# A change to a kernel

A Trainium2 kernel in raw Bass. Each change is traced through the code before it is run; then its result is given, and at the end why.

## The inputs

From the reference program:

~~~python
D_MODEL = 1024
BATCH = 1
SEQ = 512
DEPTH = 1
HEAD_DIM = 64
DIFF_HEADS = 4
DIFF_VDIM = 2 * HEAD_DIM
DIFF_WIDTH = DIFF_HEADS * DIFF_VDIM
DIL_HEADS = 4
DIL_WIDTH = DIL_HEADS * HEAD_DIM
DIL_WINDOWS = (128, 512, 2048)
DIL_DILATIONS = (1, 4, 16)
DIL_NKEYS = DIL_WINDOWS[0] // DIL_DILATIONS[0] + 1
MEM_HEADS = 4
MEM_WIDTH = MEM_HEADS * HEAD_DIM
N_MEM = 256
D_MIX = DIFF_WIDTH + DIL_WIDTH + MEM_WIDTH
C_DIFF_Q = 0
C_DIFF_K = C_DIFF_Q + DIFF_WIDTH
C_DIFF_V = C_DIFF_K + DIFF_WIDTH
C_DIL_Q = C_DIFF_V + DIFF_WIDTH
C_DIL_K = C_DIL_Q + DIL_WIDTH
C_DIL_V = C_DIL_K + DIL_WIDTH
C_MEM_Q = C_DIL_V + DIL_WIDTH
D_IN = C_MEM_Q + MEM_WIDTH
Q_BLOCK = 128
DIL_Q_BLOCK = 64
N_EXPERTS = 32
TOP_K = 4
D_FF = D_MODEL
SWIGLU_ALPHA = 1.702
SWIGLU_LIMIT = 7.0
MOE_BLOCK = 256
NORM_EPS = 1e-5
kernel_name = "hymba_diff_dilated_mem_moe_block"
_drawn_inputs = setup_inputs
def setup_inputs(seed: int = 0) -> dict:
    key = jax.random.key(seed)
    ks = jax.random.split(key, 18)
    f32 = jnp.float32
    def nrm(k, shape, scale):
        return jax.random.normal(k, shape, f32) * scale
    return {
        "x": nrm(ks[0], (BATCH, SEQ, D_MODEL), 1.0),
        "mem": nrm(ks[1], (BATCH, N_MEM, D_MODEL), 1.0),
        "attn_norm_g": 1.0 + nrm(ks[2], (DEPTH, D_MODEL), 0.02),
        "mem_norm_g": 1.0 + nrm(ks[3], (DEPTH, D_MODEL), 0.02),
        "w_in": nrm(ks[4], (DEPTH, D_MODEL, D_IN), D_MODEL ** -0.5),
        "diff_lambda_qk": nrm(ks[5], (DEPTH, 4, HEAD_DIM), 0.1),
        "diff_subln_g": 1.0 + nrm(ks[6], (DEPTH, DIFF_VDIM), 0.02),
        "w_mem_kv": nrm(ks[7], (DEPTH, D_MODEL, 2 * MEM_WIDTH), D_MODEL ** -0.5),
        "w_out": nrm(ks[8], (DEPTH, D_MIX, D_MODEL), D_MIX ** -0.5),
        "ffn_norm_g": 1.0 + nrm(ks[9], (DEPTH, D_MODEL), 0.02),
        "w_router": nrm(ks[10], (DEPTH, D_MODEL, N_EXPERTS), D_MODEL ** -0.5),
        "b_router": nrm(ks[11], (DEPTH, N_EXPERTS), 0.01),
        "w_gate_up": nrm(ks[12], (DEPTH, N_EXPERTS, D_MODEL, 2 * D_FF), D_MODEL ** -0.5),
        "b_gate_up": nrm(ks[13], (DEPTH, N_EXPERTS, 2 * D_FF), 0.01),
        "w_down": nrm(ks[14], (DEPTH, N_EXPERTS, D_FF, D_MODEL), D_FF ** -0.5),
        "b_down": nrm(ks[15], (DEPTH, N_EXPERTS, D_MODEL), 0.01),
        "final_norm_g": 1.0 + nrm(ks[16], (D_MODEL,), 0.02),
    }
def setup_inputs(seed=0):
    import zlib
    import numpy as np
    out = dict(_drawn_inputs(seed))
    spreads = {}
    factors = {'mem_norm_g': 6.366,
     'b_gate_up': 23.871,
     'b_down': 27.567,
     'final_norm_g': 8.171,
     'diff_lambda_qk': 3.029,
     'diff_subln_g': 6.07,
     'ffn_norm_g': 3.053,
     'b_router': 4.22}
    for name, (base, spread) in spreads.items():
        noise = np.random.default_rng([zlib.crc32(name.encode()), seed]).standard_normal(out[name].shape)
        drawn = base * np.exp(spread * noise) if base else spread * noise
        out[name] = __import__('jax').numpy.asarray(drawn.astype(out[name].dtype))
    for name, factor in factors.items():
        out[name] = (out[name] * factor).astype(out[name].dtype)
    return out
~~~

## The kernel

This version passes the check below. Parts that the changes do not touch are left out, as marked.

~~~python
import math
from contextlib import ExitStack
import numpy as np
import concourse.bass as bass
from concourse import mybir
F32 = mybir.dt.float32
F32R = mybir.dt.float32r
I32 = mybir.dt.int32
U32 = mybir.dt.uint32
ALU = mybir.AluOpType
ACT = mybir.ActivationFunctionType
AX_X = mybir.AxisListType.X
P = 128
D = 1024
KT = D // P
S = 512
NT = S // P
MEM = 256
DH = 64
HEADS = 4
DIL = ((128, 1), (512, 4), (2048, 16))
E = 32
TOPK = 4
FF = 1024
LIMIT = 7.0
ALPHA = 1.702
SIG_LIMIT = 1.0 / (1.0 + math.exp(-ALPHA * LIMIT))
EPS = 1e-5
LAM_INIT = 0.8 - 0.6 * math.exp(-0.3 * 0)
# ... lines 30 to 32 left out
HALF = KT // 2 * UC
PHASE_A_UNITS = 8
MAX_BLOCKS = 48
MAX_LOOPS = 46
NO_ROW = 2 * TOPK * S
C_IDENT, C_TRI, C_ONES, C_IOTA = 0, P, 2 * P, 3 * P
C_TOK = 4 * P
C_ROWMOD = C_TOK + NT
C_FIRST = C_ROWMOD + 1
N_CONST = C_FIRST + 2 * NT
# ... lines 43 to 73 left out
def hymba_layer(nc, x, mem, attn_norm_g, mem_norm_g, w_in, diff_lambda_qk, diff_subln_g, w_mem_kv,
# ... lines 75 to 79 left out
    h_dram = nc.dram_tensor("normed_rows", (S, D), F32).ap()
# ... lines 81 to 89 left out
    with ExitStack() as ctx:
        def sb(name, shape, dt):
            return ctx.enter_context(nc.sbuf_tensor(name, shape, dt))
        def sem(name):
            return ctx.enter_context(nc.semaphore(name))
        raw = sb("raw", [P, 6, HALF], F32)
        w_hi = sb("w_hi", [P, 4, HALF], F32R)
        w_lo = sb("w_lo", [P, 4, HALF], F32R)
        R = sb("turned", [P, 2 * KT * S], F32R)
        F = sb("arena", [P, 15360], F32)
        cst = sb("cst", [P, N_CONST], F32)
        gains = sb("gains", [P, 3 * KT + 1], F32)
        stat = sb("stat", [P, 8, 8], F32)
        nrm = sb("nrm", [P, 4, 16], F32)
        lamw = sb("lamw", [P, 8], F32)
        gu_psum = ctx.enter_context(nc.psum_tensor("gu_bank", [P, 4 * 512], F32))
        psum = [gu_psum[:, i * 512:(i + 1) * 512] for i in range(4)]
        turn_psum = ctx.enter_context(nc.psum_tensor("turn_bank", [P, 2 * 512], F32))
        psum += [turn_psum[:, i * 512:(i + 1) * 512] for i in range(2)]
        end_psum = ctx.enter_context(nc.psum_tensor("bank", [P, 2 * 512], F32))
# ... lines 110 to 113 left out
        rank_psum, count_psum = psum[4][:, 0:NT * E], psum[5][:, 0:E]
        first_psum, tab_psum = psum[6][:, 0:2], psum[5][:, 0:2 * MAX_BLOCKS]
        exp_psum = psum[5][:, 2 * MAX_BLOCKS:3 * MAX_BLOCKS]
        pair_turn = turn_psum[:, :].rearrange("p (j s) -> p j s", j=2)
        ident = cst[:, C_IDENT:C_IDENT + P]
        tri = cst[:, C_TRI:C_TRI + P]
        ones = cst[:, C_ONES:C_ONES + P]
        iota = cst[:, C_IOTA:C_IOTA + P]
        g_attn, g_mem, g_ffn = (gains[:, i * KT:(i + 1) * KT] for i in range(3))
# ... lines 123 to 128 stand in the diff
            if half == 15:
                return R[:, 0:HALF], R[:, KT * S:KT * S + HALF]
            slot = half - 11 if 12 <= half < 15 else half % 4
            return w_hi[:, slot, :], w_lo[:, slot, :]
        xr = F[:, 0:4096].rearrange("p (t d) -> p t d", t=NT)
        x1 = [F[:, d0:d0 + D] for d0 in (2 * D, 3 * D, 0, D)]
# ... lines 135 to 137 left out
        gain_rows = F[0:3 * KT + 1, 14592:14592 + P]
        qk = F[:, 0:7168].rearrange("p (i s) -> p i s", i=14)
        dil_v = F[:, 7168:8192].rearrange("p (t n) -> p t n", t=NT)
        mem_v = F[:, 8192:8704].rearrange("p (t n) -> p t n", t=2)
# ... lines 142 to 146 left out
        xn = F[:, 4096:8192].rearrange("p (t d) -> p t d", t=NT)
        hT = raw[:, 4, :].rearrange("p (i k s) -> p i k s", i=2, k=KT)
        g_row = F[:, 12288:13312]
# ... lines 150 to 167 left out
        chosen_sum = small(2 * E).rearrange("p (i e) -> p i e", i=2)
        first_key = small(NT)
        chosen = small(NT * E).rearrange("p (t e) -> p t e", t=NT)
# ... lines 171 to 183 left out
        first_hot = F[:, 8192:8704].rearrange("p (t s) -> p t s", t=NT)
# ... lines 185 to 188 left out
        end_turned, past_end = F[0:E, 15008:15009], F[0:E, 15016:15016 + MAX_BLOCKS]
# ... lines 190 to 196 left out
        idx_gather = F[:, 15000:15001].bitcast(I32)
# ... lines 198 to 203 left out
        h_row = F[:, 4096:5120]
# ... lines 205 to 212 left out
        hx, lx = (R[:, i * D:(i + 1) * D].rearrange("p (k s) -> p k s", k=KT) for i in (0, 1))
        ha, la = (R[:, i * D:(i + 1) * D].rearrange("p (k s) -> p k s", k=KT) for i in (2, 3))
        bias = R[:, 4 * D:5 * D]
        pick = R[:, 7 * D:7 * D + P]
        gains_turned, gains_ready = sem("gains_turned"), sem("gains_ready")
# ... lines 218 to 220 left out
        hi_ready, lo_ready, half_used = sem("hi_ready"), sem("lo_ready"), sem("half_used")
        dve_seq = sem("dve_seq")
        squares = sem("squares")
        normed = sem("normed")
        turn_in, turn_hi, turn_lo = sem("turn_in"), sem("turn_hi"), sem("turn_lo")
        proj_in, proj_out = sem("proj_in"), sem("proj_out")
        lam_dots, lam_exp, lam_ready = sem("lam_dots"), sem("lam_exp"), sem("lam_ready")
        sc_ready, max_done, exp_done, prob_ready = (
            sem(n) for n in ("sc_ready", "max_done", "exp_done", "prob_ready"))
        pt_in, pt_out, mix_lo, pv_done, out_done, rows_normed = (
            sem(n) for n in ("pt_in", "pt_out", "mix_lo", "pv_done", "out_done", "rows_normed"))
        x_again, wo_in, wo_done = [sem(f"x_again{i}") for i in range(2)], sem("wo_in"), sem("wo_done")
        rows_out = sem("rows_out")
# ... lines 234 to 241 stand in the diff
        bias_in_s, bias_ready = sem("bias_in_s"), sem("bias_ready")
        idx_ready, h_in, y_sent = (sem(n) for n in ("idx_ready", "h_in", "y_sent"))
        xtp_done, xhi_ready, xlo_ready = sem("xtp_done"), sem("xhi_ready"), sem("xlo_ready")
        atp_done, ahi_ready, alo_ready = sem("atp_done"), sem("ahi_ready"), sem("alo_ready")
        pick_ready = sem("pick_ready")
        map_ready, map_in, map_out, part_in, part_added = (
            sem(n) for n in ("map_ready", "map_in", "map_out", "part_in", "part_added"))
# ... lines 249 to 251 left out
        gf_in, fin_sum, fin_out, tail_go = sem("gf_in"), sem("fin_sum"), sem("fin_out"), sem("tail_go")
# ... lines 253 to 264 left out
        STEPS = len(tasks) + LAG_V
# ... lines 266 to 279 left out
        N_DENSE = 13
# ... lines 281 to 302 left out
        LAST_PV = STEPS - 3
# ... lines 304 to 334 left out
        GU, DN = KT, KT // 2
# ... lines 336 to 339 left out
        def _(sp):
            sp.dma_start(mr, mem_rows).then_inc(mem_in, 16)
            sp.dma_start(cst[:, :], const).then_inc(const_in, 16)
            for i, g in enumerate((attn_norm_g, mem_norm_g, ffn_norm_g)):
                sp.dma_start(gain_rows[i * KT:(i + 1) * KT, :], g.rearrange("o (k p) -> (o k) p", p=P)).then_inc(gains_in, 16)
            sp.dma_start(gain_rows[3 * KT:, :], diff_subln_g).then_inc(gains_in, 16)
            def first_phase(half):
                u, k0 = (half // 2, half % 2 * (KT // 2)) if half < 12 else out_halves[half - 12]
# ... lines 348 to 356 stand in the diff
                if half == 3:
                    sp.dma_start(pos, postab.rearrange("h p u -> p h u")).then_inc(pos_in, 16)
            sp.wait_ge(sc_ready, N_DIFF)
            sp.dma_start(F[:, 2 * D:4 * D].rearrange("p (t d) -> p t d", t=2), x_rows[:, 0:2, :]).then_inc(x_again[0], 16)
            sp.wait_ge(pt_in, turned[("mix", 0, NT - 1)] + 1)
            sp.dma_start(F[:, 0:2 * D].rearrange("p (t d) -> p t d", t=2), x_rows[:, 2:4, :]).then_inc(x_again[1], 16)
            def gate_up(e, k, i, free=None):
                if free is not None:
                    sp.wait_ge(lo_ready, free)
                sp.dma_start(raw[:, i % 6, :].rearrange("p (e n) -> p e n", e=1),
                             gu_dram[bass.ds(e, 1), :, k, :]
                             .rearrange("e p n -> p e n")).then_inc(raw_in[i % 6], 16)
# ... lines 369 to 373 left out
            for k in range(4):
                gate_up(0, k, k, 13 + k)
            sp.wait_ge(mix_lo, 2 * NT)
# ... lines 377 to 383 stand in the diff
            sp.wait_ge(lg_in, NT)
            gate_up(0, 4, 4)
            sp.wait_ge(exp_ready, 1)
            loops = sp.value_load(loops_i[0:1, :], min_val=E - 1, max_val=MAX_LOOPS)
# ... lines 388 to 420 left out
        def _(pool):
# ... lines 422 to 425 left out
            pool.wait_ge(max_done, real[("dil", 1, NT - 1)] + 1)
# ... lines 427 to 437 stand in the diff
                    pool.dma_start(bias_in[r0:r0 + E, :].rearrange("e (c n) -> e c n", c=2),
                                   b_gate_up[0].rearrange("e (c g n) -> g e c n", c=2, g=2)[g]).then_inc(bias_in_s, 16)
            pool.wait_ge(exp_ready, 1)
            loops = pool.value_load(loops_i[0:1, :], min_val=E - 1, max_val=MAX_LOOPS)
            def gather(column, n):
                n = n if isinstance(n, int) else pool.snap(n)
                pool.tensor_copy(idx_gather, tok_i[:, column]).then_inc(idx_ready, 1)
                pool.wait_ge(idx_ready, n)
                pool.sem_inc(gather_go, 1)
# ... lines 447 to 453 stand in the diff
                pool.dma_start(b_dn[t * E:(t + 1) * E, :], b_down[0]).then_inc(gf_in, 16)
            pool.tensor_copy(idx_scatter, y_row_i[:, bass.ds(loops, 1)]).then_inc(idx_ready, 1)
            pool.wait_ge(idx_ready, 2)
            pool.wait_ge(row_zero, 2)
            pool.indirect_dma_start(y_dram, bass.IndirectOffsetOnAxis(idx_scatter, 0), y_row, None,
                                    bounds_check=TOPK * S - 1, oob_is_err=False).then_inc(y_sent, 16)
            def scatter(b, n_idx):
                copied, rows, sent = pool.snap(n_idx), pool.snap(b + 2), pool.snap(b * 16 + 32)
# ... lines 462 to 466 left out
                pool.indirect_dma_start(y_dram, bass.IndirectOffsetOnAxis(idx_scatter, 0), y_row, None,
                                        bounds_check=TOPK * S - 1, oob_is_err=False).then_inc(y_sent, 16)
            with pool.Fori(1, loops) as b:
                pool.wait_ge(xtp_done, b + 1)
                gather(bass.ds(b + 1, 1), b * 2 + 1)
# ... lines 472 to 484 stand in the diff
            def hi_a(half):
                hi(half, split_home(half)[0], raw[:, half % 4, :], raw_in[half % 4], 16 * (half // 4 + 1))
            def turned_half(t, q, src):
                a.wait_ge(ht_in, 2 * t + q + 1)
                if t >= 2:
                    a.wait_ge(lg_in, t - 1)
                a.activation(hT[:, t % 2, 4 * q:4 * q + 4, :], src.rearrange("p (k s) -> p k s", k=4),
                             ACT.Copy).then_inc(ht_act, 1)
# ... lines 493 to 497 left out
            def hi_m(i, b=None):
                half, value = 16 + i, raw_value(i)
                hi(half if b is None else (b - 1) * 12 + half, w_hi[:, half % 4, :], raw[:, i % 6, :],
                   raw_in[i % 6], value if b is None else (b - 1) * 32 + value)
            def mean_square(src, col):
                a.activation(junk, src, ACT.Square, scale=1.0 / math.sqrt(D),
                             accum_out=nrm[:, 0, col:col + 1]).then_inc(squares, 1)
            a.wait_ge(mem_in, 16)
            for t in range(2):
                if t:
# ... lines 508 to 540 stand in the diff
            for n in range(4, N_DENSE):
                if n % 4 == 0:
                    hi_a(n // 2 + 2)
                    hi_a(n // 2 + 3)
                proj_evac(n, *dsts[n - 4])
            for i in range(STEPS):
# ... lines 547 to 591 left out
                if i in SPLIT_HI:
                    if SPLIT_HI[i] < 16:
                        hi_a(SPLIT_HI[i])
                    else:
                        hi_m(SPLIT_HI[i] - 16)
            square_rows(2, slice(0, D), 2, X1_DONE[2])
# ... lines 598 to 612 stand in the diff
                a.activation(into[:, 4 * q:4 * q + 4, :],
                             psum[6 + q][:, :].rearrange("p (k s) -> p k s", k=4), ACT.Copy).then_inc(ahi_ready, 1)
            def sigmoid(n):
                a.wait_ge(prod_ready, n)
                a.activation(sig_t, gu_psum[:, :].rearrange("p (i two) -> p two i", two=2)[:, 0, :], ACT.Sigmoid,
                             scale=ALPHA).then_inc(sig_ready, 1)
            def y_out(used, column, sent, bank=4):
                a.wait_ge(half_used, used)
                a.wait_ge(y_sent, sent)
                for c in range(2):
                    ins = a.activation(y_row[:, c * 512:(c + 1) * 512], psum[bank + c][:, :], ACT.Copy,
                                       scale=gate_t[:, column])
# ... lines 625 to 639 stand in the diff
                a.activation(y_row[:, c * 512:(c + 1) * 512], cst[:, 0:512], ACT.Copy, scale=0.0).then_inc(row_zero, 1)
            a.wait_ge(exp_ready, 1)
            loops = a.value_load(loops_i[0:1, :], min_val=E - 1, max_val=MAX_LOOPS)
# ... lines 643 to 681 left out
        def _(v):
            seq = [0]
            def link(ins):
                seq[0] += 1
                ins.then_inc(dve_seq, 1)
                v.wait_ge(dve_seq, seq[0])
# ... lines 688 to 701 left out
            def lo(half, home, raw_ap):
                v.wait_ge(hi_ready, half + 1)
                v.tensor_tensor(home[1], raw_ap, home[0].bitcast(F32), ALU.subtract).then_inc(lo_ready, 1)
            def lo_a(half):
                lo(half, split_home(half), raw[:, half % 4, :])
            def lo_m(i, b=None):
# ... lines 708 to 727 stand in the diff
                link(v.tensor_tensor_reduce(lam_in[:, 2 * j, :], lam_in[:, 2 * j, :], lam_in[:, 2 * j + 1, :],
                                            1.0, 0.0, ALU.mult, ALU.add, lamw[:, j:j + 1]))
            v.tensor_copy(lamw[:, 6:8], lamw[:, 0:2]).then_inc(lam_dots, 1)
            v.wait_ge(squares, 2 + NT)
# ... lines 732 to 748 stand in the diff
                r = real[t]
# ... lines 750 to 812 left out
            def turned_half(t, src):
                v.wait_ge(ht_in, 2 * t + 2)
                if t >= 2:
                    v.wait_ge(lg_in, t - 1)
                v.tensor_copy(hT[:, t % 2, 4:8, :], src.rearrange("p (k s) -> p k s", k=4)).then_inc(ht_dve, 1)
# ... lines 818 to 823 left out
            def choose_experts(t0, t1):
                n = t1 - t0
                link(v.tensor_copy(top_f[:, t0:t1, :], top_i[:, t0:t1, :]))
# ... lines 827 to 834 stand in the diff
                if (k, c) == (0, 0) and t % 2 == 0:
# ... lines 836 to 838 left out
                v.tensor_tensor(half_row, psum[BANK["out", j]], half_row, ALU.add).then_inc(wo_done, 1)
            for i in range(ALL_STEPS):
# ... lines 841 to 849 left out
                if i == LAST_PV + 2:
                    turned_half(2, psum[3])
                if i == LAST_PV + 3:
                    v.wait_ge(g_row_in, 16)
# ... lines 854 to 859 stand in the diff
                    combine(task(i - 1))
# ... lines 861 to 868 left out
                    finish(task(i - LAG_V))
# ... lines 870 to 883 stand in the diff
            route_top(3)
# ... lines 885 to 906 stand in the diff
            for j in (2, 3):
                link(v.scalar_tensor_tensor(out=n_blk, in0=count, scalar=float(P * j), in1=n_blk,
# ... lines 909 to 929 left out
            v.tensor_tensor(blk_hot[:, :, 1, :], blk_hot[:, :, 2, :],
                            gate_e.rearrange("p t k -> p (t k)").unsqueeze(2).to_broadcast([P, pairs, MAX_BLOCKS]),
# ... lines 932 to 938 stand in the diff
            def read_table():
                v.wait_ge(tab_in, 1)
                link(v.tensor_scalar(y_row_i, tab_psum[:, 0:MAX_BLOCKS], float(NO_ROW), None, ALU.add))
                link(v.tensor_copy(gate_t, tab_psum[:, MAX_BLOCKS:2 * MAX_BLOCKS]))
# ... lines 943 to 948 stand in the diff
                v.tensor_copy(loops_i, n_blk[:, 0:1]).then_inc(exp_ready, 1)
                v.wait_ge(exp_ready, 1)
            def split_biases():
                v.wait_ge(bias_in_s, 64)
                v.wait_ge(half_used, 16)
                up_bias = bias_in.rearrange("p (i two) -> p two i", two=2)[:, 1, :]
                link(v.tensor_scalar(up_bias, up_bias, 1.0, None, ALU.add))
                link(v.tensor_copy(bias, bias_in))
# ... lines 957 to 966 stand in the diff
                                high[:, 4 * q:4 * q + 4, :].bitcast(F32), ALU.subtract).then_inc(alo_ready, 1)
            def choose(into, ready, column):
                v.tensor_scalar(into, cst[:, C_ROWMOD:C_ROWMOD + 1].to_broadcast([P, P]), exp_f[:, column], None,
                                ALU.is_equal).then_inc(ready, 1)
            def clamp(n):
# ... lines 972 to 975 left out
                v.scalar_tensor_tensor(out=up_t, in0=pairs[:, 0, :], scalar=LIMIT, in1=up_t, op0=ALU.min,
                                       op1=ALU.mult).then_inc(prod_ready, 1)
            def activate(n, turns):
                v.wait_ge(sig_ready, n)
                if turns is not None:
# ... lines 981 to 1003 stand in the diff
            with v.Fori(1, loops) as b:
# ... lines 1005 to 1064 left out
        def _(pe):
            def three(bank, a, b, first=False, last=False):
                pe.matmul(bank, a[0], b[0], start=first, stop=False)
                pe.matmul(bank, a[0], b[1], start=False, stop=False)
                return pe.matmul(bank, a[1], b[0], start=False, stop=last)
            def w_part(slot, c0, c1):
                return w_hi[:, slot, c0:c1], w_lo[:, slot, c0:c1]
# ... lines 1072 to 1077 stand in the diff
                    if k % 4 == 0:
# ... lines 1079 to 1087 stand in the diff
                if part != 0:
                    ins.then_inc(half_used if is_last else proj_in, 1)
            def project_out(j):
                t, k, c = OUTS[j]
                half = 12 + 2 * k + c
# ... lines 1093 to 1100 left out
            def turn_x1(t, q, bank):
                pe.wait_ge(wo_done, X1_DONE[t] - 1 + q)
                for k in range(4):
                    c0 = (4 * q + k) * P
                    ins = pe.transpose(bank[:, k * P:(k + 1) * P], x1[t][:, c0:c0 + P], ident)
                ins.then_inc(ht_in, 1)
# ... lines 1107 to 1114 stand in the diff
                        ins = pe.matmul(bank, hT[:, t % 2, k, :], w_rt[:, k, :], start=k == 0, stop=k == KT - 1)
                ins.then_inc(lg_in, 1)
            def fill(kind, n, part):
# ... lines 1118 to 1124 left out
                    turn_x1(0, n, psum[BANK[kind, n]])
                else:
# ... lines 1127 to 1152 stand in the diff
                t = task(i)
                if is_real(t):
                    kind, h, qb = t
                    r = real[t]
                    if r == N_DIFF:
                        pe.wait_ge(proj_out, 20)
# ... lines 1159 to 1229 left out
            pe.wait_ge(out_done, NR)
            turn_x1(3, 0, psum[0])
# ... lines 1232 to 1272 stand in the diff
                pe.wait_ge(pick_ready, n_pick)
                for c in range(4):
                    rows = slice(c % 2 * 2 * E, (c % 2 + 1) * 2 * E)
# ... lines 1276 to 1278 left out
            def turn_rows(n_h):
                pe.wait_ge(h_in, n_h)
                for k in range(KT):
                    ins = pe.transpose(psum[6 + k // 4][:, k % 4 * P:(k % 4 + 1) * P],
                                       h_row[:, k * P:(k + 1) * P], ident)
                ins.then_inc(xtp_done, 1)
# ... lines 1285 to 1290 left out
            def down(j, i, b, rows=(ha, la), bank=4):
                slot = half_in(i, b)
                for kk in range(2):
                    k = 2 * j + kk
                    for c in range(2):
                        at0 = kk * D + c * 512
# ... lines 1297 to 1313 stand in the diff
                pe.wait_ge(sig_ready, b)
                pe.wait_ge(xlo_ready, b * 2 + 2)
                for k in range(GU):
                    gate_up(k, GU + k, b)
                    if k == 2:
# ... lines 1319 to 1325 stand in the diff
            b = loops
            pe.wait_ge(sig_ready, b)
            pe.wait_ge(xlo_ready, b * 2 + 2)
# ... lines 1329 to 1383 left out
~~~

## The check

Each version is built for the chip and then run in the instruction-level simulator with its race detector on. The run must end, and the outputs must be finite and agree with the reference within bounds. A version can fail by a data race, a semaphore race, a deadlock, NaN or inf, wrong values, a read of memory that it has not written, or a refusal by the build. The simulator fills memory that was never written with NaN and refuses most reads of bytes that still belong to an earlier tile.

## Change 1, to the kernel above

~~~diff
--- before.py
+++ after.py
@@ -123,6 +123,7 @@
         g_mix = gains[:, 3 * KT:3 * KT + 1]
         act_hi = R[:, 0:KT * S].rearrange("p (k s) -> p k s", k=KT)
         act_lo = R[:, KT * S:].rearrange("p (k s) -> p k s", k=KT)
+        mem_hi, mem_lo = (w[:, 3, :].rearrange("p (k s) -> p k s", k=KT) for w in (w_hi, w_lo))
         mix_hi = [w_hi[:, 0, :].rearrange("p (k s) -> p k s", k=4), act_hi[:, 4:8, :]]
         mix_low = [w_lo[:, 0, :].rearrange("p (k s) -> p k s", k=4), act_lo[:, 4:8, :]]
         def split_home(half):
@@ -234,8 +235,8 @@
         router_in, g_row_in = sem("router_in"), sem("g_row_in")
         ht_in, ht_act, ht_dve, lg_in, z_out = (sem(n) for n in ("ht_in", "ht_act", "ht_dve", "lg_in", "z_out"))
         w_rt_ready, top_ready, gates_e = sem("w_rt_ready"), sem("top_ready"), sem("gates_e")
-        first_ready, first_in, first_idx, exp_ready, past_ready = (
-            sem(n) for n in ("first_ready", "first_in", "first_idx", "exp_ready", "past_ready"))
+        first_ready, first_in, exp_in, exp_ready, past_ready = (
+            sem(n) for n in ("first_ready", "first_in", "exp_in", "exp_ready", "past_ready"))
         gather_go, scatter_go = sem("gather_go"), sem("scatter_go")
         chosen_ready, rank_in, hot_ready, tab_in, tab_ready = (
             sem(n) for n in ("chosen_ready", "rank_in", "hot_ready", "tab_in", "tab_ready"))
@@ -348,9 +349,8 @@
                 sp.dma_start(raw[:, half % 4, :].rearrange("p (k n) -> p k n", k=KT // 2),
                              phase_a[u][:, k0:k0 + KT // 2, :]).then_inc(raw_in[half % 4], 16)
             first_phase(0)
-            first_phase(1)
             sp.dma_start(xr, x_rows).then_inc(x_in, 16)
-            for half in range(2, 2 * PHASE_A_UNITS):
+            for half in range(1, 2 * PHASE_A_UNITS):
                 if half >= 4:
                     sp.wait_ge(lo_ready, half - 3)
                 first_phase(half)
@@ -377,7 +377,7 @@
             sp.wait_ge(pv_done, NR)
             gate_up(0, 5, 5)
             for t in (0, 2, 3):
-                sp.wait_ge(normed, 6 + t + 1)
+                sp.wait_ge(normed, 6 + t + 1 + t // 3)
                 sp.dma_start(h_dram[t * P:(t + 1) * P, :], xn[:, t, :]).then_inc(rows_out, 16)
             gate_up(0, 6, 6, 17)
             gate_up(0, 7, 7, 18)
@@ -427,11 +427,9 @@
             pool.dma_start(g_row, ffn_norm_g.to_broadcast([P, D])).then_inc(g_row_in, 16)
             pool.wait_ge(normed, 6 + 2)
             pool.dma_start(h_dram[P:2 * P, :], xn[:, 1, :]).then_inc(y_sent, 16)
-            pool.wait_ge(first_idx, 1)
             pool.wait_ge(rows_out, 16 * (NT - 1))
             pool.wait_ge(y_sent, 16)
-            pool.indirect_dma_start(h_row, None, h_dram, bass.IndirectOffsetOnAxis(idx_gather, 0),
-                                    bounds_check=S - 1, oob_is_err=False).then_inc(h_in, 16)
+            pool.wait_ge(xtp_done, 1)
             for g in range(2):
                 for i in range(2):
                     r0 = (2 * g + i) * E
@@ -447,7 +445,6 @@
                 pool.indirect_dma_start(h_row, None, h_dram,
                                         bass.IndirectOffsetOnAxis(idx_gather, 0),
                                         bounds_check=S - 1, oob_is_err=False).then_inc(h_in, 16)
-            pool.wait_ge(xtp_done, 1)
             gather(slice(1, 2), 1)
             pool.dma_start(g_final, final_norm_g.unsqueeze(0).to_broadcast([P, D])).then_inc(gf_in, 16)
             for t in range(NT):
@@ -472,13 +469,15 @@
                 scatter(b - 1, b * 2 + 2)
             scatter(loops - 1, loops * 2 + 1)
             pool.wait_ge(y_sent, loops * 16 + 32)
-            pool.wait_ge(h_in, loops * 16 + 16)
+            pool.wait_ge(h_in, loops * 16)
         @block.scalar
         def _(a):
             def hi(half, home, raw_ap, raw_sem, value):
                 a.wait_ge(raw_sem, value)
                 if not isinstance(half, int):
                     a.wait_ge(half_used, half - 3)
+                elif half == 3:
+                    a.wait_ge(half_used, 2)
                 elif half >= 4:
                     a.wait_ge(half_used, HOME_FREE.get(half, half - 3))
                 a.activation(home, raw_ap, ACT.Copy).then_inc(hi_ready, 1)
@@ -508,33 +507,35 @@
                     a.wait_ge(squares, t)
                 mean_square(mr[:, t, :], t)
             hi_a(0)
-            hi_a(1)
             a.wait_ge(gains_ready, 1)
             for k in range(KT):
                 a.wait_ge(turn_in, k + 1)
-                a.activation(act_hi[:, k, 0:MEM], psum[k][:, 0:MEM], ACT.Copy,
+                a.activation(mem_hi[:, k, :], psum[k][:, 0:MEM], ACT.Copy,
                              scale=g_mem[:, k:k + 1]).then_inc(turn_hi, 1)
             a.wait_ge(x_in, 16)
             a.wait_ge(normed, 2)
             for t in range(NT):
                 a.wait_ge(squares, 2 + t)
                 mean_square(xr[:, t, :], t)
+            hi_a(1)
             a.wait_ge(lam_dots, 1)
             a.activation(lamw[:, 2:4], lamw[:, 0:2], ACT.Exp).then_inc(lam_exp, 1)
-            hi_a(2)
-            hi_a(3)
             def proj_evac(n, dst, width):
                 wait_tile(a, n)
                 a.activation(dst, psum[proj_bank(n)][:, 0:width], ACT.Copy).then_inc(proj_out, 1)
+            def turned_x(ks):
+                for k in ks:
+                    a.wait_ge(turn_in, KT + k + 1)
+                    a.activation(act_hi[:, k, :], psum[4 + k % 4][:, :], ACT.Copy,
+                                 scale=g_attn[:, k:k + 1]).then_inc(turn_hi, 1)
+            turned_x(range(4))
+            hi_a(2)
             for j in range(2):
                 proj_evac(j, mem_k[:, j, :], MEM)
-            for t in range(2):
-                proj_evac(2 + t, mem_v[:, t, :], MEM)
-            for k in range(KT):
-                a.wait_ge(turn_in, KT + k + 1)
-                a.activation(act_hi[:, k, :], psum[k][:, :], ACT.Copy,
-                             scale=g_attn[:, k:k + 1]).then_inc(turn_hi, 1)
-            n = 4
+            proj_evac(2, mem_v[:, 0, :], MEM)
+            turned_x(range(4, KT))
+            proj_evac(3, mem_v[:, 1, :], MEM)
+            hi_a(3)
             dsts = [(qk[:, i, :], S) for i in range(8)] + [(diff_v[:, t, :], 512) for t in range(NT)]
             dsts += [(qk[:, 8 + i, :], S) for i in range(4)]
             dsts += [(dil_v[:, t, :], 256) for t in range(NT)] + [(qk[:, 12 + i, :], S) for i in range(2)]
@@ -598,15 +599,16 @@
             square_rows(3, slice(0, 512), 3, X1_DONE[3] - 1)
             turned_half(3, 0, psum[0])
             square_rows(3, slice(512, D), 4, X1_DONE[3])
+            turned_half(3, 1, psum[1])
             hi_m(2)
             a.wait_ge(top_ready, 1)
             for t in range(NT):
                 a.activation(gate_e[:, t, :], top[:, t, 0:TOPK], ACT.Exp, bias=ntop[:, t:t + 1],
                              accum_out=gate_s[:, t:t + 1]).then_inc(gates_e, 1)
             hi_m(3)
-            def turn_x(q, n):
-                a.wait_ge(xtp_done, n)
-                a.activation(hx[:, 4 * q:4 * q + 4, :],
+            def turn_x(q, n, into=hx, turned_rows=xtp_done):
+                a.wait_ge(turned_rows, n)
+                a.activation(into[:, 4 * q:4 * q + 4, :],
                              psum[6 + q][:, :].rearrange("p (k s) -> p k s", k=4), ACT.Copy).then_inc(xhi_ready, 1)
             def turn_act(q, n, into=ha):
                 a.wait_ge(atp_done, n)
@@ -625,15 +627,16 @@
                 ins.then_inc(y_free, 1)
             a.sem_inc(y_free, 1)
             a.sem_inc(ahi_ready, 1)
-            turn_x(0, 1)
-            turn_x(1, 1)
+            turn_x(0, 1, ha, first_in)
+            turn_x(1, 1, ha)
             for i in range(4, GU):
                 hi_m(i)
-            for i in range(GU, GU + 3):
+            for i in range(GU, GU + 2):
                 hi_m(i)
-            sigmoid(1)
             turn_x(0, 2)
             turn_x(1, 2)
+            hi_m(GU + 2)
+            sigmoid(1)
             hi_m(GU + 3)
             a.wait_ge(bias_ready, 2)
             for c in range(2):
@@ -708,20 +711,19 @@
                 half = 16 + i
                 lo(half if b is None else (b - 1) * 12 + half, (w_hi[:, half % 4, :], w_lo[:, half % 4, :]),
                    raw[:, i % 6, :])
-            v.wait_ge(gains_turned, 1)
-            link(v.tensor_copy(gains[:, :], psum[0][:, 0:3 * KT + 1]))
-            v.tensor_scalar(g_mix, g_mix, 1.0 - LAM_INIT, None, ALU.mult).then_inc(gains_ready, 1)
-            v.wait_ge(gains_ready, 1)
             v.wait_ge(squares, 2)
             rsqrt(2)
             for t in range(2):
                 v.tensor_scalar(mr[:, t, :], mr[:, t, :], nrm[:, 1, t:t + 1], None, ALU.mult).then_inc(normed, 1)
+            v.wait_ge(gains_turned, 1)
+            link(v.tensor_copy(gains[:, :], psum[7][:, MEM:MEM + 3 * KT + 1]))
+            v.tensor_scalar(g_mix, g_mix, 1.0 - LAM_INIT, None, ALU.mult).then_inc(gains_ready, 1)
+            v.wait_ge(gains_ready, 1)
             lo_a(0)
-            lo_a(1)
             for k in range(KT):
                 v.wait_ge(turn_hi, k + 1)
-                v.scalar_tensor_tensor(out=act_lo[:, k, 0:MEM], in0=psum[k][:, 0:MEM], scalar=g_mem[:, k:k + 1],
-                                       in1=act_hi[:, k, 0:MEM].bitcast(F32), op0=ALU.mult,
+                v.scalar_tensor_tensor(out=mem_lo[:, k, :], in0=psum[k][:, 0:MEM], scalar=g_mem[:, k:k + 1],
+                                       in1=mem_hi[:, k, :].bitcast(F32), op0=ALU.mult,
                                        op1=ALU.subtract).then_inc(turn_lo, 1)
             v.wait_ge(lam_in_s, 16)
             for j in range(2):
@@ -732,17 +734,18 @@
             rsqrt(NT)
             for t in range(NT):
                 v.tensor_scalar(xr[:, t, :], xr[:, t, :], nrm[:, 1, t:t + 1], None, ALU.mult).then_inc(normed, 1)
-            lo_a(2)
-            lo_a(3)
+            lo_a(1)
             v.wait_ge(lam_exp, 1)
             link(v.tensor_tensor(lamw[:, 4:5], lamw[:, 3:4], lamw[:, 2:3], ALU.subtract))
             link(v.tensor_scalar(lamw[:, 5:6], lamw[:, 4:5], LAM_INIT, None, ALU.subtract))
             for k in range(KT):
+                if k == 4:
+                    lo_a(2)
                 v.wait_ge(turn_hi, KT + k + 1)
-                v.scalar_tensor_tensor(out=act_lo[:, k, :], in0=psum[k][:, :], scalar=g_attn[:, k:k + 1],
+                v.scalar_tensor_tensor(out=act_lo[:, k, :], in0=psum[4 + k % 4][:, :], scalar=g_attn[:, k:k + 1],
                                        in1=act_hi[:, k, :].bitcast(F32), op0=ALU.mult,
                                        op1=ALU.subtract).then_inc(turn_lo, 1)
-            for half in range(4, 10):
+            for half in range(3, 10):
                 lo_a(half)
             v.wait_ge(pos_in, 16)
             def soft(t):
@@ -827,8 +830,8 @@
                 link(v.tensor_tensor(picked[:, t0:t1], iota[:, 0:E].unsqueeze(1).unsqueeze(1).to_broadcast([P, n, TOPK, E]),
                                      top_f[:, t0:t1, 0:TOPK].unsqueeze(3).to_broadcast([P, n, TOPK, E]), ALU.is_equal))
                 return v.tensor_reduce(chosen[:, t0:t1, :], picked[:, t0:t1].rearrange("p t k e -> p t e k"), AX_X, ALU.add)
-            def norm_rows(t):
-                v.scalar_tensor_tensor(out=xn[:, t, :], in0=x1[t], scalar=nrm[:, 1, t:t + 1], in1=g_row,
+            def norm_rows(t, cols=slice(0, D)):
+                v.scalar_tensor_tensor(out=xn[:, t, cols], in0=x1[t][:, cols], scalar=nrm[:, 1, t:t + 1], in1=g_row[:, cols],
                                        op0=ALU.mult, op1=ALU.mult).then_inc(normed, 1)
             def add_residual(j):
                 t, k, c = OUTS[j]
@@ -854,6 +857,8 @@
                     v.wait_ge(squares, 6 + 3)
                     rsqrt(3)
                     norm_rows(0)
+                if i == LAST_PV + 4:
+                    norm_rows(1)
                 if is_real(task(i)):
                     soft(task(i))
                 if is_real(task(i - 1)):
@@ -870,14 +875,12 @@
                 if i == 34:
                     v.wait_ge(router_in, 32)
                     v.tensor_tensor(w_rt, w_rt, g_ffn.unsqueeze(2).to_broadcast([P, KT, E]), ALU.mult).then_inc(w_rt_ready, 1)
-            norm_rows(1)
             v.wait_ge(z_out, 1)
             for t in range(3):
                 route_top(t)
             link(choose_experts(0, 3))
             link(v.tensor_tensor(chosen_sum[:, 0, :], chosen[:, 0, :], chosen[:, 1, :], ALU.add))
             v.tensor_tensor(chosen_sum[:, 1, :], chosen_sum[:, 0, :], chosen[:, 2, :], ALU.add).then_inc(chosen_ready, 1)
-            turned_half(3, psum[1])
             v.wait_ge(squares, 6 + 5)
             link(v.tensor_tensor(nrm[:, 0, 3:4], nrm[:, 0, 3:4], nrm[:, 0, 4:5], ALU.add))
             rsqrt(1, 3)
@@ -885,22 +888,21 @@
             choose_experts(3, 4).then_inc(chosen_ready, 1)
             v.wait_ge(chosen_ready, 2)
             v.tensor_scalar(ntop, top[:, :, 0], -1.0, None, ALU.mult).then_inc(top_ready, 1)
-            for t in (2, 3):
-                norm_rows(t)
+            norm_rows(2)
+            norm_rows(3, slice(0, 512))
             v.wait_ge(rank_in, 1)
             link(v.scalar_tensor_tensor(out=first_key, in0=chosen[:, :, 0], scalar=float(NO_ROW),
                                         in1=rank_psum.rearrange("p (t e) -> p t e", t=NT)[:, :, 0], op0=ALU.mult, op1=ALU.add))
             v.scalar_tensor_tensor(out=first_hot, in0=iota.unsqueeze(1).to_broadcast([P, NT, P]), scalar=float(NO_ROW),
                                    in1=first_key.unsqueeze(2).to_broadcast([P, NT, P]), op0=ALU.add,
                                    op1=ALU.is_equal).then_inc(first_ready, 1)
+            norm_rows(3, slice(512, D))
             link(v.tensor_tensor(lower, top_f[:, :, 0:TOPK].unsqueeze(2).to_broadcast([P, NT, TOPK, TOPK]),
                                  top_f[:, :, 0:TOPK].unsqueeze(3).to_broadcast([P, NT, TOPK, TOPK]), ALU.is_lt))
             link(v.tensor_reduce(y_at, lower.rearrange("p t k j -> p (t k) j"), AX_X, ALU.add))
             y_at_k = y_at.rearrange("p (t k) -> p t k", k=TOPK)
             link(v.tensor_tensor(y_at_k, y_at_k, cst[:, C_TOK:C_TOK + NT].unsqueeze(2).to_broadcast([P, NT, TOPK]),
                                  ALU.add))
-            v.wait_ge(first_in, 1)
-            v.tensor_scalar(idx_gather, first_psum[:, 0:1], float(NO_ROW), None, ALU.add).then_inc(first_idx, 1)
             v.wait_ge(rank_in, 2)
             count = count_psum
             link(v.tensor_scalar(n_blk, count, float(P), 1.0, ALU.is_gt, ALU.add))
@@ -932,7 +934,7 @@
                             ALU.mult)
             v.tensor_tensor(blk_hot[:, :, 0, :], blk_hot[:, :, 2, :],
                             y_at.unsqueeze(2).to_broadcast([P, pairs, MAX_BLOCKS]), ALU.mult)
-            for i in range(4):
+            def lane_compare(i):
                 v.tensor_tensor(lane_four[i], iota.unsqueeze(1).to_broadcast([P, 4, P]),
                                 loc_f[:, 4 * i:4 * i + 4].unsqueeze(2).to_broadcast([P, 4, P]),
                                 ALU.is_equal).then_inc(hot_ready, 1)
@@ -943,6 +945,7 @@
                 v.tensor_scalar(tok_i, y_row_i, 2, None, ALU.arith_shift_right).then_inc(tab_ready, 1)
                 v.wait_ge(tab_ready, 1)
             def number_blocks():
+                v.wait_ge(exp_in, 1)
                 link(v.tensor_scalar(exp_f, exp_psum, float(E - 1), None, ALU.min))
                 link(v.tensor_copy(exp_i, exp_f))
                 link(v.tensor_scalar(n_blk[:, 0:1], b_end[:, E - 1:E], 1.0, None, ALU.subtract))
@@ -957,10 +960,10 @@
                 for r0 in (E, 3 * E):
                     v.tensor_tensor(bias[r0:r0 + E, :], bias_in[r0:r0 + E, :], bias[r0:r0 + E, :].bitcast(F32),
                                     ALU.subtract).then_inc(bias_ready, 1)
-            def turn_x(q, n):
+            def turn_x(q, n, high=hx, low=lx):
                 v.wait_ge(xhi_ready, n)
-                v.tensor_tensor(lx[:, 4 * q:4 * q + 4, :], psum[6 + q][:, :].rearrange("p (k s) -> p k s", k=4),
-                                hx[:, 4 * q:4 * q + 4, :].bitcast(F32), ALU.subtract).then_inc(xlo_ready, 1)
+                v.tensor_tensor(low[:, 4 * q:4 * q + 4, :], psum[6 + q][:, :].rearrange("p (k s) -> p k s", k=4),
+                                high[:, 4 * q:4 * q + 4, :].bitcast(F32), ALU.subtract).then_inc(xlo_ready, 1)
             def turn_act(q, n, high=ha, low=la):
                 v.wait_ge(ahi_ready, n)
                 v.tensor_tensor(low[:, 4 * q:4 * q + 4, :], psum[6 + q][:, :].rearrange("p (k s) -> p k s", k=4),
@@ -981,23 +984,27 @@
                     v.wait_ge(atp_done, turns)
                 v.scalar_tensor_tensor(out=act, in0=sig_t, scalar=SIG_LIMIT, in1=up_t, op0=ALU.min,
                                        op1=ALU.mult).then_inc(act_ready, 1)
-            turn_x(0, 1)
-            turn_x(1, 2)
+            turn_x(0, 1, ha, la)
+            number_blocks()
+            for i in (1, 2, 3):
+                lane_compare(i)
+            v.wait_ge(xtp_done, 1)
+            lane_compare(0)
+            turn_x(1, 2, ha, la)
             lo_m(2)
             lo_m(3)
+            choose(pick, pick_ready, slice(0, 1))
             read_table()
-            number_blocks()
-            choose(pick, pick_ready, slice(0, 1))
             for i in range(4, GU):
                 lo_m(i)
             split_biases()
             for i in range(GU, GU + 2):
                 lo_m(i)
+            turn_x(0, 3)
+            turn_x(1, 4)
             clamp(1)
             choose(pick, pick_ready, slice(1, 2))
             lo_m(GU + 2)
-            turn_x(0, 3)
-            turn_x(1, 4)
             activate(1, None)
             lo_m(GU + 3)
             loops = v.value_load(loops_i[0:1, :], min_val=E - 1, max_val=MAX_LOOPS)
@@ -1072,6 +1079,7 @@
             def project(n, part=None):
                 u, width, turned_out, c0, s0, is_last = TILES[n]
                 bank = psum[proj_bank(n)][:, 0:width]
+                rows_hi, rows_lo = (mem_hi, mem_lo) if u == 0 else (act_hi, act_lo)
                 for k in range(KT) if part is None else range(part * (KT // 2), (part + 1) * (KT // 2)):
                     half = 2 * u + k // 4
                     at0 = k % 4 * UC + c0
@@ -1079,9 +1087,9 @@
                         pe.wait_ge(lo_ready, half + 1)
                     if turned_out:
                         ins = three(bank, w_part(half % 4, at0, at0 + P),
-                                    (act_hi[:, k, s0:s0 + width], act_lo[:, k, s0:s0 + width]), k == 0, k == KT - 1)
+                                    (rows_hi[:, k, s0:s0 + width], rows_lo[:, k, s0:s0 + width]), k == 0, k == KT - 1)
                     else:
-                        ins = three(bank, (act_hi[:, k, s0:s0 + P], act_lo[:, k, s0:s0 + P]),
+                        ins = three(bank, (rows_hi[:, k, s0:s0 + P], rows_lo[:, k, s0:s0 + P]),
                                     w_part(half % 4, at0, at0 + width), k == 0, k == KT - 1)
                     if is_last and k == 3:
                         ins.then_inc(half_used, 1)
@@ -1107,8 +1115,8 @@
             def route(t, bank):
                 pe.wait_ge(w_rt_ready, 1)
                 for q in range(2):
-                    if t == 0 or q == 0:
-                        pe.wait_ge(ht_act, q + 1 if t == 0 else t + 2)
+                    if t in (0, 3) or q == 0:
+                        pe.wait_ge(ht_act, q + 1 if t == 0 else t + 2 + q)
                     else:
                         pe.wait_ge(ht_dve, t)
                     for k in range(4 * q, 4 * q + 4):
@@ -1127,26 +1135,40 @@
                     route(0, psum[BANK[kind, n]][:, 0:E])
             pe.wait_ge(const_in, 16)
             pe.wait_ge(gains_in, 64)
-            pe.transpose(psum[0][:, 0:3 * KT + 1], gain_rows, ident[0:3 * KT + 1, 0:3 * KT + 1]).then_inc(gains_turned, 1)
-            pe.wait_ge(gains_ready, 1)
+            pe.transpose(psum[7][:, MEM:MEM + 3 * KT + 1], gain_rows, ident[0:3 * KT + 1, 0:3 * KT + 1]).then_inc(gains_turned, 1)
             pe.wait_ge(normed, 2)
             for k in range(KT):
+                if k == KT - 1:
+                    pe.wait_ge(gains_ready, 1)
                 for t in range(2):
                     ins = pe.transpose(psum[k][:, t * P:(t + 1) * P], mr[:, t, k * P:(k + 1) * P], ident)
                 ins.then_inc(turn_in, 1)
             pe.wait_ge(turn_lo, KT)
             for n in range(4):
-                project(n)
-            pe.wait_ge(normed, 6)
-            pe.wait_ge(proj_out, 4)
-            for k in range(KT):
-                for t in range(NT):
-                    ins = pe.transpose(psum[k][:, t * P:(t + 1) * P], xr[:, t, k * P:(k + 1) * P], ident)
-                ins.then_inc(turn_in, 1)
-            pe.wait_ge(turn_lo, 2 * KT)
-            for n in range(4, N_DENSE):
-                if n >= 8:
-                    pe.wait_ge(proj_out, n - 3)
+                project(n, 0)
+            def turn_rows_of_x(q):
+                pe.wait_ge(normed, 6)
+                for k in range(4 * q, 4 * q + 4):
+                    if q:
+                        pe.wait_ge(turn_lo, KT + k - 3)
+                    for t in range(NT):
+                        ins = pe.transpose(psum[4 + k % 4][:, t * P:(t + 1) * P], xr[:, t, k * P:(k + 1) * P], ident)
+                    ins.then_inc(turn_in, 1)
+            turn_rows_of_x(0)
+            for n in range(3):
+                project(n, 1)
+            turn_rows_of_x(1)
+            project(3, 1)
+            for part in range(2):
+                for n in range(4, 8):
+                    if part == 0:
+                        pe.wait_ge(proj_out, n - 3)
+                        pe.wait_ge(turn_lo, KT + 4)
+                    else:
+                        pe.wait_ge(turn_lo, 2 * KT)
+                    project(n, part)
+            for n in range(8, N_DENSE):
+                pe.wait_ge(proj_out, n - 3)
                 project(n)
             pe.wait_ge(proj_out, N_DENSE)
             for i in range(ALL_STEPS):
@@ -1232,41 +1254,45 @@
             route(2, z_psum[2])
             turn_x1(3, 1, psum[1])
             route(3, z_psum[3])
-            def rank(t):
-                bank = rank_psum[:, t * E:(t + 1) * E]
-                if t:
-                    pe.matmul(bank, ones, chosen[:, 0, :] if t == 1 else chosen_sum[:, t - 2, :], start=True, stop=False)
-                return pe.matmul(bank, tri, chosen[:, t, :], start=t == 0, stop=True)
+            ranks = [rank_psum[:, t * E:(t + 1) * E] for t in range(NT)]
             pe.wait_ge(mix_lo, 2 * NT)
             pe.wait_ge(chosen_ready, 1)
-            for t in range(NT - 1):
-                rank(t)
+            for t in range(NT):
+                if t:
+                    pe.matmul(ranks[t], ones, chosen[:, 0, :] if t == 1 else chosen_sum[:, t - 2, :], start=True, stop=False)
+                if t < NT - 1:
+                    pe.matmul(ranks[t], tri, chosen[:, t, :], start=t == 0, stop=True)
+            pe.matmul(count_psum, ones, chosen_sum[:, 1, :], start=True, stop=False)
             pe.wait_ge(chosen_ready, 2)
-            rank(NT - 1).then_inc(rank_in, 1)
-            pe.matmul(count_psum, ones, chosen_sum[:, 1, :], start=True, stop=False)
+            pe.matmul(ranks[3], tri, chosen[:, 3, :], start=False, stop=True).then_inc(rank_in, 1)
             pe.matmul(count_psum, ones, chosen[:, 3, :], start=False, stop=True).then_inc(rank_in, 1)
             pe.wait_ge(first_ready, 1)
-            for t in range(NT):
-                ins = pe.matmul(first_psum, first_hot[:, t, :], cst[:, C_FIRST + 2 * t:C_FIRST + 2 * t + 2],
-                                start=t == 0, stop=t == NT - 1)
-            ins.then_inc(first_in, 1)
+            for q in range(2):
+                pe.wait_ge(normed, 6 + NT + q)
+                for k in range(4):
+                    for t in range(NT):
+                        ins = pe.matmul(psum[6 + q][:, k * P:(k + 1) * P], xn[:, t, (4 * q + k) * P:(4 * q + k + 1) * P],
+                                        first_hot[:, t, :], start=t == 0, stop=t == NT - 1)
+                ins.then_inc(xtp_done if q else first_in, 1)
+                if q == 0:
+                    pe.wait_ge(past_ready, 1)
+                    pe.matmul(exp_psum, ones[0:E, :], past_end, start=True, stop=True).then_inc(exp_in, 1)
             def fill_table():
-                pe.wait_ge(past_ready, 1)
-                pe.matmul(exp_psum, ones[0:E, :], past_end, start=True, stop=True)
-                for i in range(NT * TOPK):
-                    if i % 4 == 0:
-                        pe.wait_ge(hot_ready, i // 4 + 1)
+                for n in range(NT * TOPK):
+                    i = (n + 4) % (NT * TOPK)
+                    if n % 4 == 0:
+                        pe.wait_ge(hot_ready, n // 4 + 1)
                     ins = pe.matmul(tab_psum, lane_hot[i], blk_hot[:, i, 0:2, :].rearrange("p j b -> p (j b)"),
-                                    start=i == 0, stop=i == NT * TOPK - 1)
+                                    start=n == 0, stop=n == NT * TOPK - 1)
                 ins.then_inc(tab_in, 1)
             def half_in(i, b):
                 half = 16 + i
                 pe.wait_ge(lo_ready, half + 1 if b is None else (b - 1) * 12 + (half + 1))
                 return half % 4
-            def gate_up(k, i, b):
+            def gate_up(k, i, b, rows=(hx, lx)):
                 slot = half_in(i, b)
                 for c in range(4):
-                    ins = three(psum[c], (hx[:, k, :], lx[:, k, :]), w_part(slot, c * 512, (c + 1) * 512),
+                    ins = three(psum[c], (rows[0][:, k, :], rows[1][:, k, :]), w_part(slot, c * 512, (c + 1) * 512),
                                 first=k == 0)
                 ins.then_inc(half_used, 1)
             def gu_bias(n_pick):
@@ -1297,17 +1323,17 @@
                         ins = three(psum[bank + c], (rows[0][:, k, :], rows[1][:, k, :]),
                                     w_part(slot, at0, at0 + 512), first=k == 0, last=k == KT - 1)
                 ins.then_inc(half_used, 1)
-            turn_rows(16)
             pe.wait_ge(xlo_ready, 1)
             for k in range(GU):
                 if k == 4:
                     pe.wait_ge(xlo_ready, 2)
-                gate_up(k, k, None)
+                gate_up(k, k, None, (ha, la))
                 if k == 1:
                     fill_table()
+                if k == GU - 2:
+                    turn_rows(16)
             pe.wait_ge(bias_ready, 2)
             gu_bias(1)
-            turn_rows(32)
             pe.wait_ge(exp_ready, 1)
             loops = pe.value_load(loops_i[0:1, :], min_val=E - 1, max_val=MAX_LOOPS)
             with pe.Fori(1, loops) as b:
@@ -1319,7 +1345,7 @@
                         turn_acts(b)
                 gu_bias(b + 1)
                 pe.wait_ge(alo_ready, b * 2)
-                turn_rows(b * 16 + 32)
+                turn_rows(b * 16 + 16)
                 pe.wait_ge(y_free, b)
                 for j in range(DN):
                     down(j, 2 * GU + j, b)
~~~

### Trace

1. Hunks in order.
 - `mem_hi, mem_lo` views on slot 3 of `w_hi`/`w_lo`.
 - Semaphore `first_idx` goes, `exp_in` comes.
 - SP: `x` loads before half 1; the `normed` value for t=3 rises by one.
 - Pool: the first indirect gather and its index wait go; `xtp_done` moves before the bias loads; the `h_in` tail value drops by 16.
 - ACT: half 3 waits `half_used` 2; x turning is split over banks 4 to 7; `turned_half(3, 1)` moves here; first `turn_x` goes to `ha`.
 - DVE: gains read from bank 7; `norm_rows` takes columns, row block 1 moves into the loop; `number_blocks()` now runs before `read_table()`; lane compares reordered.
 - PE: projections split by part; rank matmuls reordered; first block's rows gathered and turned by matmul with `first_hot`; exp matmul moves; `turn_rows` moves to k=6.

2. Slot 3 reuse. `mem_hi` is read by tiles 0 to 3. Does `hi_a(3)` overwrite it early? It waits `half_used` 2. Unit 0's last tile gives 1 at k==3 and the second at its end, so all memory-row reads are done. `lo_a(3)` follows `hi_ready` 4. Ordered.

3. Gains in bank 7. PE transposes into columns 256:281, DVE reads them, and PE waits `gains_ready` 1 before k=7 writes bank 7 columns 0:256. The bank has one engine at a time.

4. x turning. Banks 4 to 7 are first written after `turn_lo` 8, so the memory rows are out. For q=1, k=4 waits `turn_lo` 9, k=7 waits 12; each names the DVE read of that same bank, which itself follows the ACT read. Could ACT stall? Its order is x 0..3, `hi_a(2)`, evacuations 0, 1, 2, x 4..7, evacuation 3. PE issues part 1 of tiles 0..2, then turns 4..7, then tile 3. DVE does `lo_a(2)` between x 3 and 4, needing only `hi_a(2)`. No cycle. Tiles 4..7 wait `proj_out` 1..4, and part 1 waits `turn_lo` 16.

5. Counts of `normed`: 6, then blocks 0, 1, 2 give 7, 8, 9, and block 3's halves 10 and 11. SP waits 7, 9, 11; Pool 8; PE 10 then 11. These match. `norm_rows(1)` at `LAST_PV + 4` needs `ALL_STEPS` above that index; the definition is left out, so nothing is claimed.

6. `turned_half(3, 1)` on ACT: `ht_act` reads 2 after t=0, 3, 4, then 5 and 6. `route(3)` waits `t + 2 + q` = 5 and 6. Bank 1 is next written by PE gate-up, after 6. Fine.

7. Rank matmuls. Bank 4's last start=True is `ranks[3]`'s ones matmul; the later `tri` matmul there has start=False with no start between. `count_psum` is bank 5. By the Trainium skill's PSUM page a start clears bits over its own bank only, so the sum survives.

8. First block by matmul: out[d, s] sums `xn[tok, d] * first_hot[tok, s]`, the transposed gather. Both operands are SBUF F32, each output 128 columns, four groups one after another in a bank. q=0 gives `first_in` 1, q=1 gives `xtp_done` 1. ACT copies to `ha`, DVE to `la`; PE waits `xlo_ready` 1 and 2. PE's `past_ready` wait between the halves needs DVE only up to `rank_in` 2. No cycle. `h_row` covers `xn[:, 0, :]`; Pool waits `rows_out` 48 and `xtp_done` 1 before it gathers there, so that overlap is ordered.

9. Bank 5: exp matmul, then DVE reads `exp_psum` in `number_blocks` after `exp_in` 1, linked. `lane_compare(1)` gives `hot_ready` 1 afterwards, and the table matmuls wait for it. The order n=0..15 gives i=4..15, 0..3, matching compares 1, 2, 3, 0. Ordered.

10. Now the swap of `number_blocks()` and `read_table()`. Who relied on the old order? `exp_ready` is incremented once, by `v.tensor_copy(loops_i, n_blk[:, 0:1]).then_inc(exp_ready, 1)` in `number_blocks`. `tok_i` is written in `read_table` by `v.tensor_scalar(tok_i, y_row_i, 2, ...).then_inc(tab_ready, 1)`. Formerly DVE waited `tab_ready` 1 before `number_blocks`, so `exp_ready` 1 covered `tok_i`, `y_row_i` and `gate_t`.

11. Pool reads: `pool.wait_ge(exp_ready, 1)`, `value_load`, then `gather(slice(1, 2), 1)`, whose body starts `pool.tensor_copy(idx_gather, tok_i[:, column])`. Is there another wait in between? Lines 440 to 446 are printed and 447 to 453 stand in the diff: none names `tab_in` or `tab_ready`. The earlier Pool wait is `xtp_done` 1, given by PE's q=1 matmuls.

12. Does `xtp_done` 1 or `exp_ready` 1 imply the table? The table matmuls are issued after PE's `gate_up` k=0 and k=1, which come after the `xtp_done` matmuls and after `lo_ready`. DVE, after `exp_ready`, does three compares, waits `xtp_done`, does compare 0, `turn_x(1, 2, ha, la)`, `lo_m(2)`, `lo_m(3)` and `choose`, and only then waits `tab_in` 1. So Pool's copy is free to run at about `exp_ready` and `xtp_done`, while the DVE write of `tok_i` comes many instructions later. Only same-engine order protects DVE itself; Pool is another engine with no edge.

13. The same holds for `pool.tensor_copy(idx_scatter, y_row_i[:, bass.ds(loops, 1)])`: its wait is `idx_ready` 2, Pool's own, and it comes after the copy. Where `tok_i` lies is left out, so whether its bytes were written by earlier arena use is not shown. Stale indices would also make wrong gathered rows, but `bounds_check` with `oob_is_err=False` tolerates large ones.

14. Remaining: PE's `turn_rows(16)` at k=6 follows `xlo_ready` 2 for banks 6 and 7, and `h_in` 16 comes from this same Pool gather. The loop value `b * 16 + 16` and the tail `loops * 16` agree with one gather fewer. No deadlock.

15. Weighing: the one fault found is the unordered Pool read of `tok_i` (and `y_row_i`) against the DVE write in `read_table`. It holds on every schedule, since no wait separates them. A data race is the forecast; a report of unwritten bytes at the same read is the lesser possibility, as the placement is not printed, and wrong values would come later.

Verdict before the run: it fails with a data race (chance of passing: 6 in 100).

### Result

The version failed with a data race.

~~~text
RaceCondition: Single-core race (core 0)
WRITE(arena) without proper synchronization with prior op READ(arena) which is PE instruction #1316, but this WRITE is only synchronized with PE instructions through #1291. The current op is SDMA packets on SWDGE queue 0 (qPoolDynamic) engines 0,1,2,3,4,5,6,7,8,9,10,11,12,13,14,15 (#10 on engine 0).
Prior Instruction I-4126 :  PE Matmult wait:S[hot_ready]>=1 out=[dt.float32@turn_bank_set+512:[[1024, 128], [1, 96]]] in=[dt.float32@arena_set+11840:[[15360, 128], [1, 96]], dt.float32@arena_set+8704:[[15360, 128], [1, 128]]] start_tensor_calc=True stop_tensor_calc=False tile_size=(128, 128) tile_position=(0, 0) 
Current Instruction I-391 :  PL DMACopy out=[dt.float32@arena_set+11264:[[15360, 128], [1, 1024]]] in=[dt.float32@in_final_norm_g_dram_set:[[0, 128], [1, 1024]]] queue=qPoolDynamic mode=Copy oob_is_err=True cce_op=AluOpType.bypass single_packet=False ant_dge_precooked=False  update:S[gf_in]+=16
~~~

## Trying a fix

The write is Pool's `g_final` load, arena columns 11264 to 12287. PE instruction #1316 is the first table matmul: it waits `hot_ready` 1 and reads `blk_hot` at 11840 to 11935, inside that range. Pool is ordered only behind PE #1291. Formerly `exp_ready` came after `read_table()`, hence after `tab_in` and every table matmul. With `number_blocks()` moved forward, `exp_ready` 1 precedes the table, and `xtp_done` 1 precedes `fill_table()`. Steps 10 to 13 found the same missing edge through `tok_i` and `y_row_i`, but not this load. Pool needs an edge from the finished table. `tab_ready` 1, given by the `tok_i` write after `tab_in` 1, supplies it for all three uses. A wait on `tab_in` would leave the index reads open.

~~~diff
--- before.py
+++ after.py
@@ -437,4 +437,5 @@
                                    b_gate_up[0].rearrange("e (c g n) -> g e c n", c=2, g=2)[g]).then_inc(bias_in_s, 16)
             pool.wait_ge(exp_ready, 1)
+            pool.wait_ge(tab_ready, 1)
             loops = pool.value_load(loops_i[0:1, :], min_val=E - 1, max_val=MAX_LOOPS)
             def gather(column, n):
~~~

The wait stands before Pool's index copies and the `g_final` load, so all follow the table matmuls and DVE's table reads. The early `number_blocks()` stays. No cycle appears: the table is filled after k=1, while PE first needs Pool's gather at k=6, and the bias loads are issued before the wait. `tab_ready` has one printed increment. The remaining risk is a second fault in the reordered start, or a left-out user of `exp_ready`; a pass is likelier. Chance of passing: 79 in 100.

The patched version passed the check.

The run confirms that a Pool wait on `tab_ready` 1 is enough for the check; the patched version was not run on a chip. The patch cures the fault and keeps the early `number_blocks()`. Pool's `value_load` of `loops_i` now also waits for the table, which it does not need. By the code, the same wait directly before `gather(slice(1, 2), 1)` would order the three uses too. No run tested the `tok_i` and `y_row_i` pairs alone.

## Why change 1 failed

The deciding rule is from the Trainium skill's big-picture page: engines run independently and are ordered only by semaphores. Before the change, DVE raised `exp_ready` after it had passed its own waits on the finished table, so Pool's one wait also protected the table's operands and results. With `number_blocks()` ahead of `read_table()`, that wait no longer covers the table, so a chip could overwrite `blk_hot` before PE reads it, or gather with stale indices (not run).

The trace in hindsight. Steps 10 to 12 decided it, and what they say of Pool holds. One clause of step 12 is false: DVE is not protected by same-engine order only, since `read_table` waits on `tab_in` and on `tab_ready`. The trace named another pair, though: "the unordered Pool read of `tok_i` (and `y_row_i`)". It never examined the `g_final` load over `blk_hot`, which the same missing wait allows. The failing run does not report the `tok_i` pair; by the code it is real, and the patched version orders it. Steps 5, 6 and 13 touch left-out lines (`ALL_STEPS`, the `ht_act` evacuations, where `tok_i` lies). The passing run of the patched version settles the doubts of steps 5 and 6, for the simulator only. It does not settle step 13's, since with the patch Pool reads `tok_i` after DVE has written it.

To carry over. When a block that raises a semaphore is moved ahead of another block on the same engine, list every waiter on that semaphore and check what it reads or overwrites, DMA loads into reused memory included, that only the old order had covered.
